# Earlier loading of the second layer's norm gains and small index weights on the GpSimd queue

A Trainium2 kernel in raw Bass, reviewed for correctness before it was run.

## The reference

~~~python
import math
import jax, jax.numpy as jnp
from jax import lax
import numpy as np
D_MODEL = 1024
BATCH = 1
SEQ = 512
DEPTH = 2
CHUNK = 64
EPS = 1e-6
ROPE_THETA = 10000.0
A_WIDTH = 512
A_GROUPS = 4
A_GROUP_DIM = A_WIDTH // A_GROUPS
A_BLOCK = 128
B_HEADS = 4
B_HEAD_DIM = 128
B_WIDTH = B_HEADS * B_HEAD_DIM
IDX_HEADS = 8
IDX_DIM = 64
TOPK_MAX = 256
Q_BLOCK = 128
SPLIT_SIZES = (A_WIDTH, A_WIDTH, A_WIDTH,
               B_WIDTH, B_WIDTH, B_WIDTH, B_WIDTH,
               IDX_HEADS * IDX_DIM, IDX_DIM, IDX_HEADS,
               D_MODEL, D_MODEL)
IN_WIDTH = sum(SPLIT_SIZES)
kernel_name = "hybrid_gmlp_dsa_gated_trunk"
def rms_norm(x, g):
    x32 = x.astype(jnp.float32)
    y = x32 * lax.rsqrt(jnp.mean(x32 * x32, axis=-1, keepdims=True) + EPS)
    return (y * g.astype(jnp.float32)).astype(x.dtype)
def layer_norm(x, g, b):
    x32 = x.astype(jnp.float32)
    mu = jnp.mean(x32, axis=-1, keepdims=True)
    xc = x32 - mu
    y = xc * lax.rsqrt(jnp.mean(xc * xc, axis=-1, keepdims=True) + EPS)
    return (y * g.astype(jnp.float32) + b.astype(jnp.float32)).astype(x.dtype)
def rope_tables(s, dim, dtype):
    pos = jnp.arange(s, dtype=jnp.float32)
    inv = ROPE_THETA ** (-jnp.arange(0, dim, 2, dtype=jnp.float32) / dim)
    ang = pos[:, None] * inv[None, :]
    return jnp.cos(ang).astype(dtype), jnp.sin(ang).astype(dtype)
def apply_rope(x, cos, sin):
    x1, x2 = jnp.split(x, 2, axis=-1)
    c = cos[:, None, :]
    s = sin[:, None, :]
    return jnp.concatenate([x1 * c - x2 * s, x1 * s + x2 * c], axis=-1)
def split_columns(proj):
    points = []
    acc = 0
    for size in SPLIT_SIZES[:-1]:
        acc += size
        points.append(acc)
    return jnp.split(proj, points, axis=-1)
def spatial_gating_branch(u, v, z, ws, bs, ln_g, ln_b):
    b, s, _ = u.shape
    v = layer_norm(v, ln_g, ln_b)
    chunk_id = jnp.arange(A_BLOCK) // CHUNK
    mask = chunk_id[None, :] <= chunk_id[:, None]
    w = jnp.where(mask[None], ws, jnp.zeros_like(ws))
    vb = v.reshape(b, s // A_BLOCK, A_BLOCK, A_GROUPS, A_GROUP_DIM)
    mixed = jnp.einsum('gij,bnjgc->bnigc', w, vb) + bs.T[:, :, None]
    return u * mixed.reshape(b, s, A_WIDTH) * jax.nn.silu(z)
def sparse_attention_branch(q, k, v, qi, ki, wi, topk):
    b, s, h, dh = q.shape
    nb = s // Q_BLOCK
    key_chunk = jnp.arange(s) // CHUNK
    ki32 = ki.astype(jnp.float32)
    gather = jax.vmap(lambda arr, ix: arr[ix])
    att_scale = B_HEAD_DIM ** -0.5
    idx_scale = (IDX_DIM ** -0.5) * (IDX_HEADS ** -0.5)
    def block(args):
        n, qb, qib, wib = args
        q_chunk = (n * Q_BLOCK + jnp.arange(Q_BLOCK)) // CHUNK
        admissible = key_chunk[None, :] <= q_chunk[:, None]
        logits = jnp.einsum('bqhd,bsd->bqhs', qib.astype(jnp.float32), ki32)
        score = jnp.einsum('bqh,bqhs->bqs', wib.astype(jnp.float32), jax.nn.relu(logits)) * idx_scale
        score = jnp.where(admissible[None], score, -jnp.inf)
        _, idx = lax.top_k(score, topk)
        valid = key_chunk[idx] <= q_chunk[None, :, None]
        kg = gather(k, idx)
        vg = gather(v, idx)
        att = jnp.einsum('bqhd,bqkhd->bqhk', qb, kg).astype(jnp.float32) * att_scale
        att = jnp.where(valid[:, :, None, :], att, -jnp.inf)
        p = jax.nn.softmax(att, axis=-1).astype(v.dtype)
        return jnp.einsum('bqhk,bqkhd->bqhd', p, vg)
    to_blocks = lambda t: jnp.moveaxis(t.reshape((b, nb, Q_BLOCK) + t.shape[2:]), 1, 0)
    out = lax.map(block, (jnp.arange(nb), to_blocks(q), to_blocks(qi), to_blocks(wi)))
    return jnp.moveaxis(out, 0, 1).reshape(b, s, h * dh)
def setup_inputs(seed: int = 0) -> dict:
    key = jax.random.key(seed)
    ks = jax.random.split(key, 16)
    f32 = jnp.float32
    nrm = lambda k, shape, scale: jax.random.normal(k, shape, f32) * scale
    return {
        "x": jax.random.normal(ks[0], (BATCH, SEQ, D_MODEL), f32),
        "norm_g": 1.0 + nrm(ks[1], (DEPTH, D_MODEL), 0.02),
        "w_in": nrm(ks[2], (DEPTH, D_MODEL, IN_WIDTH), D_MODEL ** -0.5),
        "gate_b": nrm(ks[3], (DEPTH, 2, D_MODEL), 0.02),
        "a_ln_g": 1.0 + nrm(ks[4], (DEPTH, A_WIDTH), 0.02),
        "a_ln_b": nrm(ks[5], (DEPTH, A_WIDTH), 0.02),
        "a_ws": nrm(ks[6], (DEPTH, A_GROUPS, A_BLOCK, A_BLOCK), A_BLOCK ** -0.5),
        "a_bs": 1.0 + nrm(ks[7], (DEPTH, A_GROUPS, A_BLOCK), 0.02),
        "q_norm_g": 1.0 + nrm(ks[8], (DEPTH, B_HEAD_DIM), 0.02),
        "k_norm_g": 1.0 + nrm(ks[9], (DEPTH, B_HEAD_DIM), 0.02),
        "w_oa": nrm(ks[10], (DEPTH, A_WIDTH, D_MODEL), A_WIDTH ** -0.5),
        "w_ob": nrm(ks[11], (DEPTH, B_WIDTH, D_MODEL), B_WIDTH ** -0.5),
        "w_out": nrm(ks[12], (DEPTH, D_MODEL, D_MODEL), D_MODEL ** -0.5),
    }
def reference(x, norm_g, w_in, gate_b, a_ln_g, a_ln_b, a_ws, a_bs, q_norm_g, k_norm_g,
              w_oa, w_ob, w_out):
    b, s, _ = x.shape
    topk = min(TOPK_MAX, s // 4)
    cos_q, sin_q = rope_tables(s, B_HEAD_DIM, x.dtype)
    cos_i, sin_i = rope_tables(s, IDX_DIM, x.dtype)
    for l in range(DEPTH):
        h = rms_norm(x, norm_g[l])
        proj = jnp.einsum('bsd,de->bse', h, w_in[l])
        (a_u, a_v, a_z, b_q, b_k, b_v, b_z, i_q, i_k, i_w, g_a, g_b) = split_columns(proj)
        y_a = spatial_gating_branch(jax.nn.gelu(a_u), jax.nn.gelu(a_v), a_z,
                                    a_ws[l], a_bs[l], a_ln_g[l], a_ln_b[l])
        q = apply_rope(rms_norm(b_q.reshape(b, s, B_HEADS, B_HEAD_DIM), q_norm_g[l]), cos_q, sin_q)
        k = apply_rope(rms_norm(b_k.reshape(b, s, B_HEADS, B_HEAD_DIM), k_norm_g[l]), cos_q, sin_q)
        v = b_v.reshape(b, s, B_HEADS, B_HEAD_DIM)
        qi = apply_rope(i_q.reshape(b, s, IDX_HEADS, IDX_DIM), cos_i, sin_i)
        ki = apply_rope(i_k[:, :, None, :], cos_i, sin_i)[:, :, 0, :]
        att = sparse_attention_branch(q, k, v, qi, ki, i_w, topk)
        y_b = att * jax.nn.silu(b_z)
        o_a = jnp.einsum('bse,ed->bsd', y_a, w_oa[l])
        o_b = jnp.einsum('bse,ed->bsd', y_b, w_ob[l])
        merged = jax.nn.sigmoid(g_a + gate_b[l, 0]) * o_a + jax.nn.sigmoid(g_b + gate_b[l, 1]) * o_b
        x = x + jnp.einsum('bsd,de->bse', merged, w_out[l])
    return x
_drawn_inputs = setup_inputs
def setup_inputs(seed=0):
    import zlib
    import numpy as np
    out = dict(_drawn_inputs(seed))
    spreads = {}
    factors = {'norm_g': 3.473,
     'gate_b': 8.0,
     'a_ln_g': 8.0,
     'a_ln_b': 8.0,
     'a_bs': 8.0,
     'q_norm_g': 8.0,
     'k_norm_g': 8.0}
    for name, (base, spread) in spreads.items():
        noise = np.random.default_rng([zlib.crc32(name.encode()), seed]).standard_normal(out[name].shape)
        drawn = base * np.exp(spread * noise) if base else spread * noise
        out[name] = __import__('jax').numpy.asarray(drawn.astype(out[name].dtype))
    for name, factor in factors.items():
        out[name] = (out[name] * factor).astype(out[name].dtype)
    return out
~~~

## The kernel before

This version passed the check below.

Parts that the change does not touch are left out, as marked.

~~~python
from contextlib import ExitStack
import concourse.bass as bass
import numpy as np
from concourse import mybir
from concourse.alu_op_type import AluOpType as ALU
F32 = mybir.dt.float32
F32R = mybir.dt.float32r
ACT = mybir.ActivationFunctionType
AX = mybir.AxisListType
P = 128
DEPTH, SEQ, D = 2, 512, 1024
CHUNK = 64
EPS = 1e-6
ROPE_THETA = 10000.0
A_WIDTH, A_GROUPS = 512, 4
HEADS, DH = 4, 128
IH, ID = 8, 64
TOPK = min(256, SEQ // 4)
SPLITS = dict(u=A_WIDTH, va=A_WIDTH, za=A_WIDTH, q=HEADS * DH, k=HEADS * DH, vb=HEADS * DH, zb=HEADS * DH,
              iq=IH * ID, ik=ID, iw=IH, ga=D, gb=D)
COL = dict(zip(SPLITS, np.cumsum([0] + list(SPLITS.values())[:-1]).tolist()))
IN_WIDTH = sum(SPLITS.values())
TILES = SEQ // P
ORDER = [1, 0, 3, 2]
assert TOPK >= P
KD = D // P
W512 = 512
SMALL = ID + IH
INDEX = IH * ID + SMALL
ROT_I = (IH + 1) * ID
ATT_SCALE = DH ** -0.5
IDX_SCALE = ID ** -0.5 * IH ** -0.5
FILL = -(2.0 ** 126)
TAKEN = -(2.0 ** 127)
SILU_HALF = 0.5
GROUPS = [
    ("iq", "w_in", COL["iq"], 4), ("k", "w_in", COL["k"], 4), ("q", "w_in", COL["q"], 4),
    ("vb", "w_in", COL["vb"], 4), ("va", "w_in", COL["va"], 4), ("u", "w_in", COL["u"], 4),
    ("zb", "w_in", COL["zb"], 4), ("za", "w_in", COL["za"], 4),
    ("ga", "w_in", COL["ga"], 4), ("ga", "w_in", COL["ga"] + W512, 4),
    ("oa", "w_oa", 0, 8),
    ("gb", "w_in", COL["gb"], 4), ("gb", "w_in", COL["gb"] + W512, 4),
    ("ob", "w_ob", 0, 8),
    ("out", "w_out", 0, 14),
]
N_PARAMS = 5
TOKEN_MAJOR = {"iq", "k", "q", "vb", "va", "out"}
FIRST_JOB = np.cumsum([0] + [g[3] for g in GROUPS]).tolist()
NJOBS = FIRST_JOB[-1]
NQ = 4
RAW = 4
WARM_UP = 20
GBANKS = 3
PRODUCTS = ["a11", "a12", "s5", "s6", "s3", "s4", "a22"]
W_BLOCK = {"a11": (0, 0), "a12": (1, 0), "s5": (0, 1), "s6": (1, 1), "s3": (1, 1), "s4": (0, 1), "a22": (1, 0)}
W_ADDS = {"s5", "s3", "s4", "a22"}
W_HOME = {"a11": (0, 0), "a12": (0, 1), "s5": (1, 0), "s6": (1, 1), "s3": (0, 0), "s4": (1, 0), "a22": (1, 1)}
SUM_BANK = {"a11": (2, 1), "a12": (7, 3), "s5": (5, 6), "s6": (5, 6), "s3": (2, 1), "s4": (2, 1), "a22": (2, 1)}
OPENS = {"a11", "a12", "s5"}
GOES_TO = {"a11": (0, 0, 1), "a12": (0, 0, 1), "s5": (1, 1, -1), "s6": (0, 1, -1), "s3": (0, 1, -1), "s4": (1, 1, -1),
           "a22": (1, 0, 1)}
HALF_K = KD // 2
OUT_G = len(GROUPS) - 1
OUT_U = OUT_G * NQ
UNITS = OUT_U + 2 * len(PRODUCTS)
LATE_UNITS = [0, 1, 3, 4, 5, 6, 7, 8, 9, 10]
# ... lines 67 to 69 left out
JOB_IQ, JOB_K, JOB_Q, JOB_VB, JOB_VA, JOB_U, JOB_ZB, JOB_ZA, JOB_GA, JOB_OA, JOB_GB, JOB_OB, JOB_OUT = (
    jobs_of(n) for n in ("iq", "k", "q", "vb", "va", "u", "zb", "za", "ga", "oa", "gb", "ob", "out"))
PLAIN = JOB_OUT[0]
BANK_USES = [sum(n % GBANKS == b for n in range(PLAIN)) + (b > 0) for b in range(GBANKS)]
# ... lines 74 to 80 left out
TILE_DONE = {t: max(n - PLAIN + 1 for n in JOB_OUT if tiles_of_job(n)[2] == t) for t in range(TILES)}
assert [TILE_DONE[t] for t in ORDER] == [9, 10, 13, 14]
AFTER_QI = {JOB_IQ[t] + 2: t for t in range(TILES)}
AFTER_K = {JOB_K[t] + 2: t for t in range(TILES)}
AFTER_Q = {JOB_Q[t] + 2: t for t in range(TILES)}
IDX_STEPS = [(b, h) for b in range(1, TILES) for h in range(IH)]
AFTER_IDX = {6 + n // 2: [n - n % 2, n - n % 2 + 1] for n in range(len(IDX_STEPS))}
AFTER_WS = JOB_VA[2]
LN_TILES = {JOB_ZB[0]: [0, 1], JOB_ZB[1]: [2, 3]}
AFTER_MIX = {JOB_ZB[3]: [0, 1], JOB_ZA[0]: [2, 3]}
ATT_STEPS = [(h, b) for b in range(TILES) for h in range(HEADS)]
_slots = list(range(JOB_ZA[2], JOB_GA[-1] + 1)) + JOB_OA[1::2] + JOB_GB
AFTER_ATT = {_slots[i]: i for i in range(len(ATT_STEPS) + 2)}
SPLIT_YB = {JOB_GB[4]: [0, 1], JOB_GB[5]: [2], JOB_GB[6]: [3]}
assert min(SPLIT_YB) > max(AFTER_ATT)
X_AFTER = {2: [1], 3: [2], 4: [3]}
ROUNDS = TOPK // 8
TOPK_SLOTS = {10: [(1, 1)], 11: [(1, 1)], 12: [(1, 2)], 13: [(1, 2)], 14: [(1, 2)], 15: [(1, 3)], 16: [(1, 3)],
              17: [(1, 2)], 18: [(2, 3)], 19: [(2, 3)], 20: [(2, 3)], 21: [(2, 3)], 22: [(2, 3)],
              23: [(2, 1), (3, 2)], 28: [(3, 2)], 29: [(3, 1)], **{s: [(3, 1)] for s in range(32, 43)}}
class Signal:
    def __init__(self, ctx, nc, name, per_layer, seeded=True):
        self.sem, self.per = ctx.enter_context(nc.semaphore(name)), per_layer
# ... lines 104 to 106 left out
class Steps:
    def __init__(self, ctx, nc, name):
        self.sem, self.n, self.waited = ctx.enter_context(nc.semaphore(name)), 0, 0
# ... lines 110 to 123 left out
def trunk(nc, x, norm_g, w_in, gate_b, a_ln_g, a_ln_b, a_ws, a_bs, q_norm_g, k_norm_g, w_oa, w_ob, w_out,
          ident, rope_cs, out):
    ctx = ExitStack()
    with ctx:
        def sb(name, shape, dt=F32, keep=ctx):
            return keep.enter_context(nc.sbuf_tensor(name, shape, dt))
        w_hi1 = sb("w_hi1", [P, KD, W512], F32R)
        with ExitStack() as early:
            index_hi = sb("index_hi", [P, KD, INDEX], F32R, keep=early)
            s_raw = sb("s_raw", [P, KD, SMALL], keep=early)
        w_hi0 = sb("w_hi0", [P, KD, W512], F32R)
        with ExitStack() as early:
# ... lines 136 to 164 left out
        with ExitStack() as early:
            norm_bc = sb("norm_bc", [P, D], keep=early)
            lng_bc = sb("lng_bc", [P, A_WIDTH], keep=early)
            lnb_bc = sb("lnb_bc", [P, A_WIDTH], keep=early)
# ... lines 169 to 209 left out
        bank = [ctx.enter_context(nc.psum_tensor(f"bank{i}", [P, W512], F32)) for i in range(8)]
        def sig(name, per, seeded=True):
            return Signal(ctx, nc, name, per, seeded)
        s_x0 = [ctx.enter_context(nc.semaphore(f"x_in{t}")) for t in range(TILES)]
        s_small_in = sig("small_weights_in", 16, False)
        s_norm0 = ctx.enter_context(nc.semaphore("first_norm_in"))
        s_norm = ctx.enter_context(nc.semaphore("second_norm_in"))
# ... lines 217 to 219 left out
        s_wraw = [ctx.enter_context(nc.semaphore(f"weights_raw{i}")) for i in range(RAW)]
        s_wadd = [ctx.enter_context(nc.semaphore(f"weights_added{i}")) for i in range(RAW)]
# ... lines 222 to 225 left out
        s_init = ctx.enter_context(nc.semaphore("tiles_initialised"))
# ... lines 227 to 265 left out
        s_mhi = sig("merged_pair_hi", KD // 2)
        s_mlo = sig("merged_pair_lo", KD // 2)
        s_bhi = sig("merged_bottom_hi", 1)
        s_blo = sig("merged_bottom_lo", 1)
        s_qk = sig("scores", len(ATT_STEPS))
        s_max = sig("score_max", len(ATT_STEPS))
# ... lines 272 to 276 left out
        s_yb = sig("yb_ready", TILES)
        s_ybhi = sig("yb_hi_written", HEADS)
        s_yblo = sig("yb_lo_written", HEADS)
        s_xback = sig("x_reloaded", 16, False)
        s_res = sig("residual_added", len(JOB_OUT))
        s_s5 = sig("s5_pair_made", HALF_K // 2)
        s_s5hi = sig("s5_pair_hi_written", HALF_K // 2)
        s_s5lo = sig("s5_pair_lo_written", HALF_K // 2)
        s_s6 = sig("s6_s3_made", 1)
        s_s4 = sig("s4_made", 1)
        s_shi3 = sig("s6_s3_s4_hi_written", 3)
        s_slo3 = sig("s6_s3_s4_lo_written", 3)
        s_out = ctx.enter_context(nc.semaphore("out_stored"))
        s_stash = sig("x_stashed_tiles_01", 16, False)
        s_stash2 = sig("x_stashed_tiles_23", 16, False)
        s_eye = ctx.enter_context(nc.semaphore("identity_in"))
        vec = Steps(ctx, nc, "vector_steps")
        act_ = Steps(ctx, nc, "scalar_steps")
        poo = Steps(ctx, nc, "gpsimd_steps")
        def seed(engine, *signals):
            for s in signals:
                engine.sem_inc(s.sem, s.per)
        block = ctx.enter_context(nc.Block())
        def block_cols(b):
            at = sum(P * (c + 1) for c in range(1, b))
            return slice(at, at + P * (b + 1))
        def weights(g):
            if g == 0:
                return index_hi[:, :, 0:W512], index_lo[:, :, 0:W512]
            return (w_hi1[:], w_lo1[:]) if g % 2 else (w_hi0[:], w_lo0[:])
        def slot_free(layer, g):
            if g >= 2:
                return s_job.at(layer, FIRST_JOB[g - 1])
            return s_job.at(layer, (job_of("s3", 1) + 1 if g == 0 else NJOBS) - NJOBS)
        def raw_slot(layer, u):
            return (layer * UNITS + u) % RAW
        def landed(layer, u):
            slot = raw_slot(layer, u)
            before = [(k, v) for k in range(layer + 1) for v in range(UNITS if k < layer else u + 1)
                      if raw_slot(k, v) == slot and unit_adds(v) == unit_adds(u)]
            return (s_wadd if unit_adds(u) else s_wraw)[slot], 16 * len(before)
        def unit_adds(u):
            return u >= OUT_U and PRODUCTS[(u - OUT_U) // 2] in W_ADDS
        def out_weights(layer, u):
            name, part = PRODUCTS[(u - OUT_U) // 2], (u - OUT_U) % 2
            low, half = W_BLOCK[name]
            row = low * HALF_K * P + 2 * part * P
            return w_out[layer:layer + 1, row:row + 2 * P, half * W512:(half + 1) * W512] \
                .rearrange("a (k p) n -> p (a k) n", p=P)
        def out_home(name):
            region, upper = W_HOME[name]
            k = slice(HALF_K * upper, HALF_K * upper + HALF_K)
            return ((w_hi1, w_lo1) if region else (w_hi0, w_lo0)), k
        def home(layer, u):
            if u < OUT_U:
                g, qt = divmod(u, NQ)
                return [w[:, 2 * qt:2 * qt + 2] for w in weights(g)], slot_free(layer, g)
            i, part = divmod(u - OUT_U, 2)
            name = PRODUCTS[i]
            pair, k = out_home(name)
            used = dict(a11=FIRST_JOB[OUT_G - 1], a12=FIRST_JOB[OUT_G - 1], s5=PLAIN, s6=PLAIN, s3=job_of("a11", 1) + 1,
                        s4=job_of("s5", 1) + 1, a22=job_of("s6", 1) + 1)[name]
            return [w[:, k.start + 2 * part:k.start + 2 * part + 2] for w in pair], s_job.at(layer, used)
        def small_view(tile, s):
            return tile[:, 2 * s:2 * s + 2].rearrange("p a (b q) -> p (a b) q", b=2)
        def top(tile, k=slice(0, HALF_K)):
            return tile[:, k, 0:SEQ // 2]
        def bottom(tile, k=slice(0, HALF_K)):
            return tile[:, k, SEQ // 2:SEQ]
        def left_operand(name):
            upper = slice(HALF_K, KD)
            return {"a11": (top(h_hi), top(h_lo)), "a12": (top(h_hi, upper), top(h_lo, upper)),
                    "a22": (bottom(h_hi, upper), bottom(h_lo, upper)), "s5": (bottom(h_hi), bottom(h_lo)),
                    "s6": (small_view(yb_hi, 0), small_view(yb_lo, 0)),
                    "s3": (small_view(yb_hi, 1), small_view(yb_lo, 1)),
                    "s4": (s4_hl[:, 0], s4_hl[:, 1])}[name]
        s4_raw = t_half[:].rearrange("p a (b q) -> p (a b) q", b=2)
        SUMS = ["s6", "s3", "s4"]
        def raw_sum(name):
            return {"s6": top(g_b, slice(HALF_K, KD)), "s3": top(g_b), "s4": s4_raw}[name]
        def quarters_in(j, engine):
            g = next(i for i in range(len(GROUPS)) if FIRST_JOB[i] <= j < FIRST_JOB[i + 1])
            if g == OUT_G:
                return [OUT_U + 4 + i for i, job in enumerate(LATE_UNITS) if job == j - PLAIN]
            slots = [0, 1, 2, 2] if GROUPS[g][3] == NQ else dict(scalar=[0, 1, 2, 3], vector=[1, 2, 4, 5])[engine]
            return [NQ * (g + 1) + qt for qt in range(NQ) if slots[qt] == j - FIRST_JOB[g]]
        @block.sync
        def _(sp):
            def x_in(i):
                t = ORDER[i]
                sp.dma_start(x_sb[:, t, :], x[t * P:(t + 1) * P, :]).then_inc(s_x0[i], 16)
            x_in(0)
            for layer in range(DEPTH):
                for u in range(UNITS):
                    g, qt = divmod(u, NQ)
                    if layer == 0:
                        for i in X_AFTER.get(u, []):
                            x_in(i)
                    if unit_adds(u):
                        continue
                    if layer > 0 or u >= RAW:
                        sp.wait_ge(s_wlo.sem, s_wlo.at(layer, u - RAW + 1))
                    slot = raw_slot(layer, u)
                    if u >= OUT_U:
                        part = out_weights(layer, u)
                    else:
                        name, matrix, col, _ = GROUPS[g]
                        src = dict(w_in=w_in, w_oa=w_oa, w_ob=w_ob)[matrix][layer:layer + 1]
                        if matrix in ("w_oa", "w_ob"):
                            part = src[:, qt * P:(qt + 1) * P, :].rearrange("a p (c n) -> (a p) c n", c=2)
                        else:
                            part = src[:, 2 * qt * P:(2 * qt + 2) * P, col:col + W512] \
                                .rearrange("a (k p) n -> p (a k) n", p=P)
                    sp.dma_start(w_raw[:, slot], part).then_inc(s_wraw[slot], 16)
            for name in ("a12", "s3", "s4", "a22"):
                for pos in range(2):
                    n = job_of(name, pos)
                    _, _, t, half, _ = tiles_of_job(n)
                    cols = slice(half * W512, (half + 1) * W512)
                    sp.wait_ge(s_res.sem, s_res.at(DEPTH - 1, n - PLAIN + 1))
                    sp.dma_start(out[t * P:(t + 1) * P, cols], x_sb[:, t, cols]).then_inc(s_out, 16)
            sp.wait_ge(s_out, 16 * 2 * TILES)
        @block.gpsimd
        def _(pool):
            seed(pool, s_xg, s_cos)
            for layer in range(DEPTH):
                l = slice(layer, layer + 1)
                pool.wait_ge(s_mlo.sem, s_mlo.at(layer, 0))
                pool.wait_ge(s_blo.sem, s_blo.at(layer, 0))
                pool.wait_ge(s_s5lo.sem, s_s5lo.at(layer, 0))
                pool.wait_ge(s_slo3.sem, s_slo3.at(layer, 0))
                if layer:
                    pool.dma_start(norm_bc[:], norm_g[layer]).then_inc(s_norm, 16)
                pool.dma_start(s_raw[:], w_in[l, :, COL["ik"]:COL["ik"] + SMALL]
                               .rearrange("a (k p) n -> p (a k) n", p=P)).then_inc(s_small_in.sem, 16)
                pool.wait_ge(s_xn.sem, s_xn.at(layer, 1))
                pool.dma_start(rope[:], rope_cs).then_inc(s_rope.sem, 16)
                for dst, src in ((kg_bc, k_norm_g), (qg_bc, q_norm_g)):
                    pool.dma_start(dst[:], src[l].to_broadcast([P, dst.shape[1]])).then_inc(s_kq.sem, 16)
                parameters = [
                    (lng_bc, a_ln_g[l].to_broadcast([P, A_WIDTH])),
                    (lnb_bc, a_ln_b[l].to_broadcast([P, A_WIDTH])),
                    (bs_bc, a_bs[l].rearrange("a (g i) -> a g i", g=A_GROUPS).to_broadcast([P, A_GROUPS, P])),
                    (ws_raw, a_ws[l].rearrange("a g i j -> i (a g) j")),
                    (gate_raw, gate_b[l].rearrange("a p c -> (a p) c"))]
                pool.wait_ge(s_xn.sem, s_xn.at(layer, 2))
                pool.wait_ge(s_res.sem, s_res.at(layer, 0))
                for t in range(TILES):
                    pool.wait_ge(s_x0[t], 16)
                stash = out.rearrange("(t p) d -> p t d", p=P)
                pool.dma_start(stash[:, 0:2], x_sb[:, 0:2]).then_inc(s_stash.sem, 16)
                pool.wait_ge(s_kq.sem, s_kq.at(layer, 32))
                pool.wait_ge(s_rope.sem, s_rope.at(layer, 16))
                def times_cos(n, tile, heads, dim, cos):
                    pool.wait_ge(s_rot.sem, s_rot.at(layer, n))
                    nc.gpsimd.tensor_tensor(
                        rope_a[:, 0:heads * dim].rearrange("p (h d) -> p h d", h=2 * heads),
                        tile.rearrange("p (h d) -> p h d", h=2 * heads),
                        cos.unsqueeze(1).to_broadcast([P, 2 * heads, dim // 2]), ALU.mult).then_inc(s_cos.sem, 1)
                for n in range(TILES):
                    pool.wait_ge(s_stage.sem, s_stage.at(layer, n + 1))
                    b = ORDER[n]
                    first = 0 if b else IH
                    times_cos(n, stage[:, n % 2, first * ID:ROT_I], IH + 1 - first, ID, ci[:, b])
                for n in range(2 * TILES):
                    g_bc = kg_bc if n < TILES else qg_bc
                    tile = stage[:, (TILES + n) % 2, 0:HEADS * DH].rearrange("p (h d) -> p h d", h=HEADS)
                    pool.wait_ge(s_rinv.sem, s_rinv.at(layer, n + 1))
                    poo.link(pool, nc.gpsimd.tensor_tensor(
                        tile, tile, rstd[:, HEADS * n:HEADS * n + HEADS].unsqueeze(2).to_broadcast([P, HEADS, DH]),
                        ALU.mult))
                    nc.gpsimd.tensor_tensor(tile, tile, g_bc[:].unsqueeze(1).to_broadcast([P, HEADS, DH]),
                                            ALU.mult).then_inc(s_xg.sem, 1)
                    pool.wait_ge(s_xg.sem, s_xg.at(layer, n + 1))
                    times_cos(TILES + n, stage[:, (TILES + n) % 2, 0:HEADS * DH], HEADS, DH, cq[:, n % TILES])
                    if n == 0:
                        pool.dma_start(stash[:, 2:4], x_sb[:, 2:4]).then_inc(s_stash2.sem, 16)
                    if n < N_PARAMS:
                        dst, src = parameters[n]
                        pool.dma_start(dst[:], src).then_inc(s_par.sem, 16)
                pool.wait_ge(s_yblo.sem, s_yblo.at(layer, HEADS))
                pool.wait_ge(s_stash.sem, s_stash.at(layer, 16))
                pool.wait_ge(s_stash2.sem, s_stash2.at(layer, 16))
                pool.dma_start(x_sb[:], out.rearrange("(t p) d -> p t d", p=P)).then_inc(s_xback.sem, 16)
                for u in range(OUT_U, UNITS):
                    if unit_adds(u):
                        slot = raw_slot(layer, u)
                        pool.wait_ge(s_wlo.sem, s_wlo.at(layer, u - RAW + 1))
                        pool.dma_start(w_raw[:, slot], out_weights(layer, u), accum_op=ALU.add) \
                            .then_inc(s_wadd[slot], 16)
                poo.end_layer(pool)
        @block.tensor
        def _(pe):
            seed(pe, s_job, s_xt, s_rott, s_idxp, s_wst, s_mix, s_qk, s_pt, s_pv)
            pe.wait_ge(s_eye, 16)
            def transpose_x(layer, t):
                pe.wait_ge(s_xn.sem, s_xn.at(layer, t + 1))
                if t >= 2:
                    pe.wait_ge(s_hlo.sem, s_hlo.at(layer, 2 * (t - 1)))
                for half in range(2):
                    dst = bank[3 + 2 * (t % 2) + half]
                    for k in range(4):
                        kk = 4 * half + k
                        last = nc.tensor.transpose(dst[:, k * P:(k + 1) * P], xn[:, t % 2, kk * P:(kk + 1) * P], eye[:])
                    last.then_inc(s_xt.sem, 1)
            def transpose_rotated(layer, n):
                pe.wait_ge(s_rot.sem, s_rot.at(layer, n + 1))
                if n == 0:
                    pe.wait_ge(s_hlo.sem, s_hlo.at(layer, 2 * TILES))
                else:
                    pe.wait_ge(s_rotc.sem, s_rotc.at(layer, n))
                if 1 <= n <= TILES:
                    pe.wait_ge(s_ilo.sem, s_ilo.at(layer, n))
                index = n < TILES
                for c in range(0 if index and ORDER[n] == 0 else 4):
                    last = nc.tensor.transpose(bank[5][:, c * P:(c + 1) * P], rot[:, c * P:(c + 1) * P], eye[:])
                if index:
                    last = nc.tensor.transpose(bank[6][:, 0:P], rot[:, IH * ID:IH * ID + 2 * ID], eye[:])
                last.then_inc(s_rott.sem, 1)
            def index_logits(layer, n):
                b, h = IDX_STEPS[n]
                if n < 2:
                    pe.wait_ge(s_ilo.sem, s_ilo.at(layer, TILES))
                else:
                    pe.wait_ge(s_relu.sem, s_relu.at(layer, n - 1))
                dst, q = bank[3 + n % 2][:, 0:P * (b + 1)], qi_t[:, h % 2, h // 2, (b - 1) * P:b * P]
                nc.tensor.matmul(dst, q, ki_lo[:, 0:P * (b + 1)], start=True, stop=False)
                nc.tensor.matmul(dst, q, ki_hi[:, 0:P * (b + 1)], start=False, stop=True).then_inc(s_idxp.sem, 1)
            def transpose_ws(layer):
                pe.wait_ge(s_par.sem, s_par.at(layer, 16 * N_PARAMS))
                pe.wait_ge(s_rotc.sem, s_rotc.at(layer, 3 * TILES))
                for g in range(A_GROUPS):
                    last = nc.tensor.transpose(bank[5][:, g * P:(g + 1) * P], ws_raw[:, g], eye[:])
                last.then_inc(s_wst.sem, 1)
            def mix(layer, g):
                if g == 0:
                    pe.wait_ge(s_ln.sem, s_ln.at(layer, TILES))
                    pe.wait_ge(s_wsc.sem, s_wsc.at(layer, 1))
                    pe.wait_ge(s_wsz.sem, s_wsz.at(layer, 1))
                    pe.wait_ge(s_relu.sem, s_relu.at(layer, len(IDX_STEPS)))
                for n in range(TILES):
                    last = nc.tensor.matmul(bank[3 + g][:, n * P:(n + 1) * P], v_a[:, n, g * P:(g + 1) * P],
                                            ws_t[:, g], start=True, stop=True)
                last.then_inc(s_mix.sem, 1)
            def attend(layer, i):
                if i >= 2:
                    h, b = ATT_STEPS[i - 2]
                    pe.wait_ge(s_ptc.sem, s_ptc.at(layer, i - 1))
                    if h == 0 and b:
                        pe.wait_ge(s_yb.sem, s_yb.at(layer, b))
                    for c in range(b + 1):
                        last = nc.tensor.matmul(bank[7][:, h * P:(h + 1) * P], v_b[:, c, h * DH:(h + 1) * DH],
                                                probs_t[:, c * P:(c + 1) * P], start=(c == 0), stop=(c == b))
                    last.then_inc(s_pv.sem, 1)
                if 1 <= i <= len(ATT_STEPS):
                    h, b = ATT_STEPS[i - 1]
                    pe.wait_ge(s_prob.sem, s_prob.at(layer, i))
                    if i >= 2:
                        pe.wait_ge(s_ptc.sem, s_ptc.at(layer, i - 1))
                    for c in range(b + 1):
                        last = nc.tensor.transpose(bank[5][:, c * P:(c + 1) * P],
                                                   probs[:, (i - 1) % 2, c * P:(c + 1) * P], eye[:])
                    last.then_inc(s_pt.sem, 1)
                if i < len(ATT_STEPS):
                    h, b = ATT_STEPS[i]
                    if i == 0:
                        pe.wait_ge(s_um.sem, s_um.at(layer, A_GROUPS))
                    if i >= 2:
                        pe.wait_ge(s_max.sem, s_max.at(layer, i - 1))
                    nc.tensor.matmul(bank[3 + i % 2][:, 0:P * (b + 1)], q_t[:, h, b * P:(b + 1) * P],
                                     k_t[:, h, 0:P * (b + 1)], start=True, stop=True).then_inc(s_qk.sem, 1)
            def three_pass(dst, pairs, ready=None):
                for n, (s_h, s_l, m_h, m_l) in enumerate(pairs):
                    if ready:
                        ready(n)
                    nc.tensor.matmul(dst, s_h, m_l, start=(n == 0), stop=False)
                    nc.tensor.matmul(dst, s_l, m_h, start=False, stop=False)
                    last = nc.tensor.matmul(dst, s_h, m_h, start=False, stop=(n == len(pairs) - 1))
                return last
            def out_job(layer, n):
                name, pos, t, half, _ = tiles_of_job(n)
                dst = bank[SUM_BANK[name][pos]]
                tok = slice((1 - pos) * P, (2 - pos) * P)
                if name == "a11":
                    b = SUM_BANK[name][pos]
                    pe.wait_ge(s_free[b].sem, s_free[b].at(layer, BANK_USES[b] - 1))
                elif name == "a12":
                    pe.wait_ge(s_yb.sem, s_yb.at(layer, TILES))
                elif name != "s5":
                    before = dict(s6="s5", s3="a11", s4="s3", a22="s4")[name]
                    pe.wait_ge(s_res.sem, s_res.at(layer, job_of(before, pos) - PLAIN + 1))
                (w_hi, w_lo), w_k = out_home(name)
                a_hi, a_lo = left_operand(name)
                for k in range(HALF_K):
                    if pos == 0 and k % 2 == 0:
                        pe.wait_ge(s_wlo.sem, s_wlo.at(layer, OUT_U + 2 * PRODUCTS.index(name) + k // 2 + 1))
                    if name == "a11":
                        pe.wait_ge(s_mlo.sem, s_mlo.at(layer, k // 2 + 1))
                    elif name == "a12":
                        pe.wait_ge(s_mlo.sem, s_mlo.at(layer, (HALF_K + k) // 2 + 1))
                    elif name == "s5":
                        pe.wait_ge(s_s5lo.sem, s_s5lo.at(layer, k // 2 + 1))
                    elif name == "a22":
                        pe.wait_ge(s_blo.sem, s_blo.at(layer, 1))
                    elif name in SUMS and k == 0:
                        pe.wait_ge(s_slo3.sem, s_slo3.at(layer, SUMS.index(name) + 1))
                    wk, first = w_k.start + k, k == 0 and name in OPENS
                    nc.tensor.matmul(dst[:], a_hi[:, k, tok], w_lo[:, wk], start=first, stop=False, skip_group_check=True)
                    nc.tensor.matmul(dst[:], a_lo[:, k, tok], w_hi[:, wk], start=False, stop=False, skip_group_check=True)
                    last = nc.tensor.matmul(dst[:], a_hi[:, k, tok], w_hi[:, wk], start=False, stop=(k == HALF_K - 1),
# ... lines 587 to 619 left out
            def index_job(layer, t):
# ... lines 621 to 627 left out
                if ORDER[t] == 0:
                    for k in range(KD):
                        if k % (KD // 2) == 0:
                            pe.wait_ge(s_hlo.sem, s_hlo.at(layer, 2 * t + k // (KD // 2) + 1))
                        if k == KD // 2 and t + 1 < TILES:
                            transpose_x(layer, t + 1)
                        last = products(bank[t % GBANKS], IH * ID, k, SMALL)
                    last.then_inc(s_job.sem, 1)
                    return
# ... lines 637 to 655 left out
            transpose_x(0, 0)
            for layer in range(DEPTH):
                for g in range(len(GROUPS)):
                    for j in range(GROUPS[g][3]):
                        n = FIRST_JOB[g] + j
                        if n >= NJOBS - 2 and layer + 1 < DEPTH:
                            transpose_x(layer + 1, n - NJOBS + 2)
                        if g == 0:
# ... lines 664 to 683 left out
        def _(act):
            seed(act, s_whi, s_shi, s_xstd, s_hhi, s_small, s_stage, s_rotc, s_relu, s_va, s_u, s_wsc,
                 s_lnstd, s_tanh, s_yahi, s_ga, s_gb, s_mhi, s_exp, s_ptc, s_ybhi, s_bhi, s_s5hi, s_shi3, *s_free)
            act.dma_start(eye[:], ident).then_inc(s_eye, 16)
            act.dma_start(norm_bc[:], norm_g[0]).then_inc(s_norm0, 16)
            nc.scalar.preload_act_table(ACT.Sqrt)
            def rounded(layer, u):
# ... lines 691 to 724 left out
            def evacuate(layer, n):
# ... lines 726 to 729 left out
                if n in JOB_IQ:
# ... lines 731 to 734 left out
                    if ORDER[t] == 0:
                        act_.mark(nc.scalar.activation(stage[:, t % 2, IH * ID:INDEX], src[:, 0:SMALL], ACT.Copy))
                    else:
                        half = INDEX // 2
# ... lines 739 to 884 left out
            x_std(0, 0)
            for layer in range(DEPTH):
                if layer == 0:
                    rounded(layer, 0)
                    h_rounded(layer, 0)
                    rounded(layer, 1)
                    x_std(layer, 1)
                act.wait_ge(s_small_in.sem, s_small_in.at(layer, 16))
                nc.scalar.activation(index_hi[:, :, W512:INDEX], s_raw[:], ACT.Copy).then_inc(s_shi.sem, 1)
                if layer == 0:
                    rounded(layer, 2)
# ... lines 896 to 899 left out
                for n in range(NJOBS):
# ... lines 901 to 909 left out
                    beside(layer, n)
                    if layer + 1 < DEPTH:
                        if n == JOB_OUT[9]:
                            nc.scalar.preload_act_table(ACT.Sqrt)
# ... lines 914 to 927 left out
        def _(dve):
            seed(dve, s_wlo, s_slo, s_ilo, s_ghalf, s_xn, s_hlo, s_rinv, s_rot, s_idx, s_wsz, s_lnv, s_ln, s_um, s_zused,
                 s_ya, s_yalo, s_ma, s_sum, s_mlo, s_max, s_prob, s_yb, s_yblo, s_res, s_blo, s_s5, s_s5lo, s_s6, s_s4, s_slo3)
            vec.mark(nc.vector.memset(diag[:], 0.0))
            vec.join(dve)
# ... lines 933 to 1021 left out
            def merged_lo(layer, pair):
                k = slice(2 * pair, 2 * pair + 2)
                dve.wait_ge(s_mhi.sem, s_mhi.at(layer, pair + 1))
                nc.vector.scalar_tensor_tensor(top(h_lo, k), top(g_b, k), 0.5, top(h_hi, k).bitcast(F32),
                                               ALU.mult, ALU.subtract).then_inc(s_mlo.sem, 1)
            def bottom_lo(layer):
                k = slice(HALF_K, KD)
                dve.wait_ge(s_bhi.sem, s_bhi.at(layer, 1))
                nc.vector.scalar_tensor_tensor(bottom(h_lo, k), bottom(g_b, k), 0.5, bottom(h_hi, k).bitcast(F32),
                                               ALU.mult, ALU.subtract).then_inc(s_blo.sem, 1)
            def s4_sum(layer):
                dve.wait_ge(s_sum.sem, s_sum.at(layer, HALF_K))
# ... lines 1034 to 1040 left out
            def s3_s6_sums(layer):
                upper = slice(HALF_K, KD)
                dve.wait_ge(s_s5.sem, s_s5.at(layer, HALF_K // 2))
                dve.wait_ge(s_mlo.sem, s_mlo.at(layer, KD // 2))
                vec.link(dve, nc.vector.tensor_tensor(top(g_b), bottom(g_b), top(g_b), ALU.add))
                nc.vector.tensor_tensor(top(g_b, upper), top(g_b), top(g_b, upper), ALU.subtract) \
                    .then_inc(s_s6.sem, 1)
            def s5_remainder(layer, pair):
                k = slice(2 * pair, 2 * pair + 2)
                dve.wait_ge(s_s5hi.sem, s_s5hi.at(layer, pair + 1))
                nc.vector.scalar_tensor_tensor(bottom(h_lo, k), bottom(g_b, k), 0.5, bottom(h_hi, k).bitcast(F32),
                                               ALU.mult, ALU.subtract).then_inc(s_s5lo.sem, 1)
            def sum_remainder(layer, name):
                hi, lo = left_operand(name)
                dve.wait_ge(s_shi3.sem, s_shi3.at(layer, SUMS.index(name) + 1))
                nc.vector.scalar_tensor_tensor(lo, raw_sum(name), -0.5 if name == "s3" else 0.5, hi.bitcast(F32),
                                               ALU.mult, ALU.subtract).then_inc(s_slo3.sem, 1)
            def evacuate(layer, n):
                src, free = bank[n % GBANKS], s_free[n % GBANKS]
# ... lines 1060 to 1179 left out
            def x_normalised(layer, t):
# ... lines 1181 to 1183 left out
                if t >= 2:
                    dve.wait_ge(s_xt.sem, s_xt.at(layer, 2 * (t - 1)))
                nc.vector.scalar_tensor_tensor(xn[:, t % 2], x_sb[:, ORDER[t]], rstd[:, c:c + 1], norm_bc[:],
                                               ALU.mult, ALU.mult).then_inc(s_xn.sem, 1)
            def h_remainder(layer, t):
# ... lines 1189 to 1195 left out
            def first_tile(layer):
                dve.wait_ge(s_norm if layer else s_norm0, 16)
                x_normalised(layer, 0)
            first_tile(0)
            for layer in range(DEPTH):
                if layer == 0:
                    remainder(layer, 0)
                    h_remainder(layer, 0)
                    remainder(layer, 1)
                dve.wait_ge(s_shi.sem, s_shi.at(layer, 1))
                nc.vector.tensor_tensor(index_lo[:, :, W512:INDEX], s_raw[:], index_hi[:, :, W512:INDEX].bitcast(F32),
                                        ALU.subtract).then_inc(s_slo.sem, 1)
                if layer == 0:
# ... lines 1209 to 1217 left out
                for n in range(NJOBS):
# ... lines 1219 to 1238 left out
                    if n >= 1 and n - 1 in JOB_IQ + JOB_K + JOB_Q:
                        rotated(layer, n - 1)
                    if layer + 1 < DEPTH:
                        if n == JOB_OUT[10]:
                            first_tile(layer + 1)
# ... lines 1244 to 1267 left out
def kernel(x, norm_g, w_in, gate_b, a_ln_g, a_ln_b, a_ws, a_bs, q_norm_g, k_norm_g, w_oa, w_ob, w_out):
    import concourse.bacc as bacc
    from concourse.bass_utils import run_bass_kernel_spmd
    gate = np.asarray(gate_b).reshape(DEPTH, 2, KD, P).transpose(0, 3, 1, 2).reshape(DEPTH, P, 2 * KD)
    norm_g = np.broadcast_to(np.asarray(norm_g)[:, None, :], (DEPTH, P, D))
    arrays = dict(x=np.asarray(x).reshape(SEQ, D), norm_g=norm_g, w_in=w_in, gate_b=gate, a_ln_g=a_ln_g,
                  a_ln_b=a_ln_b, a_ws=a_ws, a_bs=np.asarray(a_bs).reshape(DEPTH, A_GROUPS * P), q_norm_g=q_norm_g,
                  k_norm_g=k_norm_g, w_oa=w_oa, w_ob=w_ob, w_out=w_out, ident=np.eye(P, dtype=np.float32),
                  rope_cs=np.concatenate([*rope_tables(DH), *rope_tables(ID)], axis=2))
    arrays = {k: np.ascontiguousarray(v) for k, v in arrays.items()}
    nc = bacc.Bacc("TRN2", target_bir_lowering=False, num_devices=1)
    aps = {k: nc.dram_tensor(f"in_{k}", v.shape, F32, kind="ExternalInput").ap() for k, v in arrays.items()}
    out = nc.dram_tensor("out", (SEQ, D), F32, kind="ExternalOutput").ap()
# ... lines 1281 to 1284 left out
~~~

## The change

The change prefetches what the next layer needs first. The second layer's norm gains (`norm_bc`) and small index columns (`s_raw`) used to be loaded at the top of that layer, behind the output projection's accumulating weight loads and four waits on vector-engine signals. They are now issued from the tail of the previous layer, right after the reload of `x_sb`, the `s_raw` load through a helper `small_weights`. The next layer's first normalisation and index rounding should then find their operands already in SBUF.

~~~diff
--- before.py
+++ after.py
@@ -398,18 +398,15 @@
             sp.wait_ge(s_out, 16 * 2 * TILES)
         @block.gpsimd
         def _(pool):
             seed(pool, s_xg, s_cos)
+            def small_weights(layer):
+                pool.dma_start(s_raw[:], w_in[layer:layer + 1, :, COL["ik"]:COL["ik"] + SMALL]
+                               .rearrange("a (k p) n -> p (a k) n", p=P)).then_inc(s_small_in.sem, 16)
             for layer in range(DEPTH):
                 l = slice(layer, layer + 1)
-                pool.wait_ge(s_mlo.sem, s_mlo.at(layer, 0))
-                pool.wait_ge(s_blo.sem, s_blo.at(layer, 0))
-                pool.wait_ge(s_s5lo.sem, s_s5lo.at(layer, 0))
-                pool.wait_ge(s_slo3.sem, s_slo3.at(layer, 0))
-                if layer:
-                    pool.dma_start(norm_bc[:], norm_g[layer]).then_inc(s_norm, 16)
-                pool.dma_start(s_raw[:], w_in[l, :, COL["ik"]:COL["ik"] + SMALL]
-                               .rearrange("a (k p) n -> p (a k) n", p=P)).then_inc(s_small_in.sem, 16)
+                if layer == 0:
+                    small_weights(0)
                 pool.wait_ge(s_xn.sem, s_xn.at(layer, 1))
                 pool.dma_start(rope[:], rope_cs).then_inc(s_rope.sem, 16)
                 for dst, src in ((kg_bc, k_norm_g), (qg_bc, q_norm_g)):
                     pool.dma_start(dst[:], src[l].to_broadcast([P, dst.shape[1]])).then_inc(s_kq.sem, 16)
@@ -457,8 +454,11 @@
                 pool.wait_ge(s_yblo.sem, s_yblo.at(layer, HEADS))
                 pool.wait_ge(s_stash.sem, s_stash.at(layer, 16))
                 pool.wait_ge(s_stash2.sem, s_stash2.at(layer, 16))
                 pool.dma_start(x_sb[:], out.rearrange("(t p) d -> p t d", p=P)).then_inc(s_xback.sem, 16)
+                if layer + 1 < DEPTH:
+                    pool.dma_start(norm_bc[:], norm_g[layer + 1]).then_inc(s_norm, 16)
+                    small_weights(layer + 1)
                 for u in range(OUT_U, UNITS):
                     if unit_adds(u):
                         slot = raw_slot(layer, u)
                         pool.wait_ge(s_wlo.sem, s_wlo.at(layer, u - RAW + 1))
~~~

## The check

The check is the build for the chip, then a run in the instruction-level simulator with its race detector on. The run must end, and the outputs must be finite and agree with the reference within bounds. The ways it can end:

A. it passes
B. a data race: two accesses to the same memory (SBUF, PSUM or DRAM) that nothing orders, a PSUM bank conflict among them
C. a semaphore race: a wait that different increments can meet, or an increment or clear that is not ordered with a wait and can change what the wait sees
D. deadlock or hang: instructions wait on each other for ever, whether the build finds the cycle, the simulator stops, or the run times out
E. NaN or inf turns up in an output or on the way
F. wrong values: finite, but they differ from the reference by more than the check allows
G. a read of memory that was never written or still holds another tile's data, or an access out of bounds
H. the build refuses the kernel: no space, an operand or instruction that the hardware rules do not allow, or a check of the builder such as low-precision accumulation
I. the chip stops the program with an error

## The review, before the run

**Job timeline.** From `GROUPS`, gb is jobs 48–55, ob is 56–63 and the output products are 64–77. Attention ends in slot 51. `SPLIT_YB` sits at jobs 52, 53 and 54. The pool therefore passes `s_yblo.at(layer, HEADS)` around jobs 54–56, and the two loads now start there. Before, they started in the output phase.

**Counts.** `s_norm` still gets one 16, matched by `dve.wait_ge(s_norm if layer else s_norm0, 16)`. `s_small_in` still gets 16 per layer, matched by `s_small_in.at(layer, 16)`. Layer 1's increment follows ACT's layer-0 wait through `s_shi`, DVE and `s_yblo`. No semaphore race was found.

**Deadlock.** The new DMAs carry no waits of their own. They precede the accumulate loop, whose `s_wlo` waits are unchanged. Safe.

**Same-buffer reuse.** The layer-0 readers of `s_raw` (ACT into `index_hi`, DVE into `index_lo`) and of `norm_bc` (`x_normalised`) finish long before `s_yblo`. Safe. Shapes and sources are unchanged.

**Shared storage.** Both targets are allocated with `keep=early`, so their bytes return to the allocator when the block closes and later tensors occupy them.
- `index_hi` is 8·584·4 bytes = 18.25 KiB, and `s_raw` takes the next 2.25 KiB. `w_hi0`, allocated over them, is only 16 KiB. `s_raw` therefore lies under whatever follows `w_hi0`.
- `norm_bc` is 4 KiB at the start of its own early block, so it lies under the next lasting tensor.

The occupants are in omitted lines, but the removed waits indicate what they are. `s_mlo`, `s_blo`, `s_s5lo` and `s_slo3` are incremented by `merged_lo`, `bottom_lo`, `s5_remainder` and `sum_remainder`. Between them these read `top(g_b, k)`, the upper half of `bottom(g_b)`, the lower half of `bottom(g_b)`, then both top halves of `g_b` again plus `t_half`.

That is the complete release set for `g_b` (16 KiB), with `t_half` included. At layer 1 the waits demanded all of layer 0's increments: 4, 1, 2 and 3 above the seeds. They stood directly ahead of the `norm_bc` and `s_raw` DMAs. The obvious purpose is to keep those writes off `g_b` until its last readers finish.

**Ordering at the new place.** `s_yblo` says the yb remainders are written. The two stash waits say x has left SBUF. Neither covers `g_b`.

By then the gb jobs have been filling `g_b`. The ob jobs will turn it into the merged sum, and `merged_lo`, `s5_remainder` and `s3_s6_sums` read it in those jobs and on into jobs 64–77. A DMA landing near job 55 in any of those bytes has no order against ACT's or DVE's later accesses. The detector should report this; without it the merged activations would be finite but wrong.

**How it could be safe.** Both tensors could instead overlay attention storage that is dead at `s_yblo`. `probs` and `probs_t` would fit the norm block, and the four waits would then be leftovers. No visible allocation line supports this, the diff moves no allocation, and it would have to hold for both tensors.

**Other uses of the old waits.** The `rope`, `kg_bc` and `qg_bc` loads still wait for `s_xn.at(layer, 1)`. DVE issues that in `first_tile(layer + 1)` at `JOB_OUT[10]`, and DVE is a FIFO. The parameter loads also wait for `s_res.at(layer, 0)`. ACT's small-column write to `index_hi` follows its own layer-0 output work. These look safe.

**Numerics and build.** No arithmetic, operand form or allocation changes.

**Least trust.** The pair `pool.dma_start(norm_bc[:], norm_g[layer + 1])` and `small_weights(layer + 1)`, now ordered only after `s_yblo` and the stashes.

Chances: A 22%, B 68%, C 2%, D 1%, E 1%, F 4%, G 1%, H 1%, I 0%.

Forecast: B

## The result

The version failed with a data race.

~~~text
RaceCondition: Single-core race (core 0)
READ(g_b) without proper synchronization with prior op WRITE(norm_bc) that updates second_norm_in to 16, but this READ only waited on second_norm_in >= 0. The prior op is SDMA packets on SWDGE queue 0 (qPoolDynamic) engines 0,1,2,3,4,5,6,7,8,9,10,11,12,13,14,15 (#12 on engine 0).
Prior Instruction I-413 :  PL DMACopy out=[dt.float32@norm_bc_set:[[1024, 128], [1, 1024]]] in=[dt.float32@in_norm_g_set+131072:[[1024, 128], [1, 1024]]] queue=qPoolDynamic mode=Copy oob_is_err=True cce_op=AluOpType.bypass single_packet=False ant_dge_precooked=False  update:S[second_norm_in]+=16
Current Instruction I-7530 : DVE TensorScalarPtr wait:S[gate_b]>=9 out=[dt.float32@g_b_set:[[4096, 128], [1, 512]]] in=[dt.float32@g_b_set:[[4096, 128], [1, 512]], 1, dt.float32@bank2_set:[[512, 128], [1, 512]]] op0=AluOpType.add reverse0=False op1=AluOpType.mult reverse1=False apply_transpose=False is_tensor_scalar_addr=False is_scalar_tensor_tensor=True is_tensor_tensor_scan=False negate_second_output=False  update:S[vector_steps]++1
~~~

## The repair

A later version passed the same check. Against the failing version:

~~~diff
--- before.py
+++ after.py
@@ -449,22 +449,26 @@
                     if n == 0:
                         pool.dma_start(stash[:, 2:4], x_sb[:, 2:4]).then_inc(s_stash2.sem, 16)
                     if n < N_PARAMS:
                         dst, src = parameters[n]
                         pool.dma_start(dst[:], src).then_inc(s_par.sem, 16)
                 pool.wait_ge(s_yblo.sem, s_yblo.at(layer, HEADS))
                 pool.wait_ge(s_stash.sem, s_stash.at(layer, 16))
                 pool.wait_ge(s_stash2.sem, s_stash2.at(layer, 16))
                 pool.dma_start(x_sb[:], out.rearrange("(t p) d -> p t d", p=P)).then_inc(s_xback.sem, 16)
-                if layer + 1 < DEPTH:
-                    pool.dma_start(norm_bc[:], norm_g[layer + 1]).then_inc(s_norm, 16)
-                    small_weights(layer + 1)
                 for u in range(OUT_U, UNITS):
+                    if u == OUT_U + 8 and layer + 1 < DEPTH:
+                        pool.wait_ge(s_sum.sem, s_sum.at(layer, KD))
+                        small_weights(layer + 1)
+                    if u == UNITS - 2 and layer + 1 < DEPTH:
+                        pool.wait_ge(s_s5lo.sem, s_s5lo.at(layer, HALF_K // 2))
+                        pool.wait_ge(s_slo3.sem, s_slo3.at(layer, 2))
+                        pool.dma_start(norm_bc[:], norm_g[layer + 1]).then_inc(s_norm, 16)
                     if unit_adds(u):
                         slot = raw_slot(layer, u)
                         pool.wait_ge(s_wlo.sem, s_wlo.at(layer, u - RAW + 1))
                         pool.dma_start(w_raw[:, slot], out_weights(layer, u), accum_op=ALU.add) \
                             .then_inc(s_wadd[slot], 16)
                 poo.end_layer(pool)
         @block.tensor
         def _(pe):
             seed(pe, s_job, s_xt, s_rott, s_idxp, s_wst, s_mix, s_qk, s_pt, s_pv)
~~~

## Why

**The fault.** `norm_bc` is allocated with `keep=early`, so its bytes go to later tensors. The tool message shows that one of them is `g_b`, because a read of `g_b` meets a write of `norm_bc`. `norm_bc` holds 1024 floats per partition and `g_b` holds 4096.

Before the change, the layer-1 load of `norm_bc` stood behind `s_mlo.at(layer, 0)`, `s_blo.at(layer, 0)`, `s_s5lo.at(layer, 0)` and `s_slo3.at(layer, 0)`. At layer 1 these demand every layer-0 increment. The Vector instructions that give those increments read `g_b`, apart from the s4 remainder, which reads `t_half`.

The change drops the waits and issues `pool.dma_start(norm_bc[:], norm_g[layer + 1])` right after the reload of `x_sb`. The nearest waits there are `s_yblo`, `s_stash` and `s_stash2`. None of them speaks for `g_b`.

**How the message comes about.** The gb jobs are 48–55, the ob jobs 56–63 and the output products 64–77. The reported DVE instruction reads 512 floats per partition of `g_b` and all of `bank2`, adds, multiplies, and writes `g_b` in place. Its operands fit job 56, `JOB_OB[0]`: 56 % 3 = 2 gives `bank[2]`. Its wait `S[gate_b]>=9` fits a seed of 8 (`KD`) plus one layer-0 increment. The instruction is therefore the first gating step of ob in layer 0.

The DMA, I-413, is the prior access to the shared bytes in the message. DVE first waits on `s_norm` in `first_tile(layer + 1)` at `JOB_OUT[10]`, which is job 74. At job 56 its knowledge of `second_norm_in` is still 0, as the message says. GpSimd, for its part, had waited for nothing that follows this read.

**The repair.** The lines that remove the reported race move the `norm_bc` load to `u == UNITS - 2` and put two waits before it:
- `s_s5lo.at(layer, HALF_K // 2)`: both `s5_remainder` pairs have read the lower half of `bottom(g_b)`.
- `s_slo3.at(layer, 2)`: the s6 and s3 remainders have read the top halves. The third remainder, s4, reads `t_half`.

DVE runs `s3_s6_sums` only after all of `s_mlo`. Each remainder also waits for the ACT rounding that it checks against (`s_s5hi`, `s_shi3`). The two counts therefore stand for ACT's rounding of the s5, s6 and s3 sums as well. `s_blo` is not needed: the reported read is printed with no offset into `g_b`, so it covers the first 512 floats; a 1024-float tensor that overlaps those cannot reach the upper blocks, from float 2048 on, and `bottom_lo` reads only the upper blocks. This is real ordering, so it cures the race.

`small_weights` moves separately to `u == OUT_U + 8`, behind `s_sum.at(layer, KD)`. It did not cause this message. The wait suggests that `s_raw` overlays something last used by the merged sums. It is evidently not `g_b`, which the remainder steps still read after `s_sum` is complete.

The helper itself and the `if layer == 0` guard have nothing to do with the fault.

**Not settled.** The tool's message names one race. Whether the `s_raw` load raced as well in the failing version is not shown, nor are the tensor beneath `s_raw` and the exact offset of `norm_bc` in `g_b`.

## On a chip

Yes, it can do harm: the DMA can put finite norm gains over the gate values before job 56 reads them, and job 56's in-place write can then replace the gains that layer 1 reads, so the outputs can be wrong, and nothing in the code would report it. This rests on the code and the tool message, and on the Trainium skill's architecture overview, which says that engines synchronise only through semaphores and that unsynchronised access to the same memory is a real hazard; no chip run is shown.

## The review in hindsight

The forecast was right, and for the right reason. The deciding step was to ask what the removed waits protected: "That is the complete release set for `g_b` (16 KiB), with `t_half` included." With `keep=early` this put `norm_bc` under `g_b`, and the check of the new place, "Neither covers `g_b`", completed the argument. It also placed the conflict correctly in the ob jobs around the new issue point.

One inference went too far. The review let the same four waits speak for both targets: "The obvious purpose is to keep those writes off `g_b` until its last readers finish." The repair loads `s_raw` with `s_sum` as the only added wait, when `g_b` may still be read, and it passes. So `s_raw` evidently lies over something else. The visible text did not settle its neighbour, and a grouped wait need not mean that every load behind it shares one tensor.

## What to carry to other kernels

When a load is moved earlier, list the waits it used to stand behind and ask which bytes each one releases; a wait may guard storage shared under another tensor's name. Check each moved destination separately for storage released to later tensors, and find the last read and the last write of whatever now occupies it. In this kernel the repair used different waits for the two loads: `s_sum` for one, and `s_s5lo` with `s_slo3` for the other.
